# A change to a kernel

A Trainium2 kernel in raw Bass. Each change is traced through the code before it is run; then its result is given, and at the end why.

## The inputs

From the reference program:

~~~python
D_MODEL = 1024
BATCH = 1
SEQ = 512
DEPTH = 2
DEC_BATCH = 8
DEC_SEQ = 8
PAST_LEN = 256
PAGE_SIZE = 128
D_MIX = D_MODEL
D_CONV = D_MIX // 4
N_HEADS = 8
HEAD_DIM = 64
N_KV = 2
GROUP = N_HEADS // N_KV
D_ATT = N_HEADS * HEAD_DIM
D_POOL = D_MIX - D_CONV - D_ATT
N_POOL = 4
POOL_GD = D_POOL // N_POOL
POOL_WINDOWS = (2, 4, 8, 16)
POOL_MAX = 16
CONV_W = 31
L_BLK = 64
TOP_N = 16
WINDOW = 512
Q_BLOCK = 128
DEC_Q_BLOCK = 1
FORCE = 1e4
NEG = -1e30
TINY = 1e-30
ATT_SCALE = HEAD_DIM ** -0.5
D_FF = 2816
N_EXPERTS = 8
TOP_K = 2
D_FF_E = 1408
ALPHA = (2 * DEPTH) ** 0.25
BETA = (8 * DEPTH) ** -0.25
LN_EPS = 1e-5
OFF_GLU = 2 * D_CONV
OFF_Q = OFF_GLU + D_ATT
OFF_KC = OFF_Q + 2 * N_KV * HEAD_DIM
OFF_KS = OFF_KC + 2 * N_KV * HEAD_DIM
OFF_KW = OFF_KS + 2 * N_KV * HEAD_DIM
OFF_GATE = OFF_KW + 3 * N_HEADS
D_IN = OFF_GATE + D_POOL
IN_SPLITS = (OFF_GLU, OFF_Q, OFF_KC, OFF_KS, OFF_KW, OFF_GATE)
kernel_name = 'hymba_conv_nsa_pool_deepnorm_step'
~~~

The reference program's inputs, by name, type and shape:

~~~text
x_prompt: float32 [1, 512, 1024]
x_sample: float32 [8, 8, 1024]
cache_cmp_kv: float32 [2, 20, 128, 2, 2, 64]
cache_slc_kv: float32 [2, 20, 128, 2, 2, 64]
cache_swa_kv: float32 [2, 8, 256, 2, 2, 64]
state_conv: float32 [2, 8, 30, 256]
state_pool: float32 [2, 8, 15, 256]
page_table: int32 [8, 2]
ln_in_g: float32 [1024]
ln_in_b: float32 [1024]
w_in: float32 [2, 1024, 2072]
b_in: float32 [2, 2072]
conv_dw_w: float32 [2, 31, 256]
conv_dw_b: float32 [2, 256]
conv_ln_g: float32 [2, 256]
conv_ln_b: float32 [2, 256]
conv_pw_w: float32 [2, 256, 256]
conv_pw_b: float32 [2, 256]
cmp_pe: float32 [2, 2, 64, 64]
cmp_w: float32 [2, 2, 4096, 64]
pool_w: float32 [2, 4, 64, 64]
pool_scale: float32 [2, 256]
w_out: float32 [2, 1024, 1024]
b_out: float32 [2, 1024]
ln1_g: float32 [2, 1024]
ln1_b: float32 [2, 1024]
ln2_g: float32 [2, 1024]
ln2_b: float32 [2, 1024]
ffn_w_gu: float32 [1, 1024, 5632]
ffn_w_dn: float32 [1, 2816, 1024]
moe_w_router: float32 [1, 1024, 8]
moe_b_router: float32 [1, 8]
moe_w_gu: float32 [1, 8, 1024, 2816]
moe_w_dn: float32 [1, 8, 1408, 1024]
~~~

## The kernel

This version passes the check below. Parts that the changes do not touch are left out, as marked.

~~~python
import concourse.bass as bass
import numpy as np
from concourse import mybir
from contextlib import ExitStack
F32 = mybir.dt.float32
F32R = mybir.dt.float32r
I32 = mybir.dt.int32
ALU = mybir.AluOpType
ACT = mybir.ActivationFunctionType
AX = mybir.AxisListType
P = 128
D = 1024
KD = D // P
SEQ, NB, TB = 512, 8, 8
# ... lines 15 to 29 left out
DFF, DFE, NE = 2816, 1408, 8
NFC = DFF // 256
NEC = 6
CH = 128
ROWS = 2 * TOK
NT = NE + ROWS // CH
# ... lines 36 to 50 left out
PAR, NPAR = columns([("bin", 17), ("cw", 2 * CW), ("cb", 2), ("clg", 2), ("clb", 2), ("pwb", 2), ("psc", 2),
                     ("bo", KD), ("g1", KD), ("b1", KD), ("g2", KD), ("b2", KD)])
CON, NCON = columns([("ident", P), ("invw", 2), ("invt", 2 * PW), ("hmask", NH),
                     ("cbias", 4 * NKV * GRP * NBP), ("spast", PAST), ("snew", NPAIR * NS), ("scmp", NPAIR * NBLK)])
MCON, NMCON = columns([("ustrict", P), ("ones", P), ("rev", NE), ("iota", NE), ("task", NE * NT), ("iota1", P), ("rb", NE)])
def schedule():
    out = [("lm", "lnc"), ("lv", "act")]
    for l in range(DEPTH):
        out += [(f"{n}.{l}", "dve" if n[0] == "a" else "act") for key in ("glu", "kcks", "kwp") for n in TILES[key]]
        out += [(f"gate.{l}", "act"), (f"cmp0.{l}", "dve"), (f"q0.{l}", "act"), (f"q1.{l}", "act"), (f"q2.{l}", "act")]
        out += [(f"cm.{l}", "lnc"), (f"q3.{l}", "act")]
        out += [(f"vt{t}.{l}", "act") for t in range(5)] + [(f"cvar.{l}", "act")]
        out += [(f"cmp1.{l}", "dve"), (f"pm0.{l}", "act"), (f"pm1.{l}", "act"), (f"vct.{l}", "act"), (f"gs.{l}", "dve")]
        out += [(f"pw{c}.{l}", "act") for c in range(2)]
        out += [(f"o{m}.{l}", "dve") for m in range(KD)]
        out += [(f"lm1.{l}", "lnc"), (f"lv1.{l}", "act")]
        if l == 0:
            for c in range(NFC + 1):
                if c < NFC:
                    out += [(f"fg0.{c}", "act"), (f"fu0.{c}", "dve"), (f"fg1.{c}", "act"), (f"fu1.{c}", "dve")]
                if c > 0:
                    out += [(f"fd{m}.{c - 1}", "dve") for m in range(KD)]
            out += [("lm2", "lnc"), ("lv2", "act")]
        else:
            out += [("rl", "act"), ("rt", "dve"), ("ht0", "act"), ("ht1", "act"), ("rk", "dve")] + [(f"ht{t}", "act") for t in range(2, 5)]
    return out
def in_order(eng, own):
    counts = {}
    def done(ins, event=own, start=0):
        ins.then_inc(event, 1)
        counts[id(event)] = counts[id(event)] + 1 if id(event) in counts else 1
        eng.wait_ge(event, start + counts[id(event)])
    return done
def program(nc, a):
    sched = schedule()
    ZI = {name: n for n, (name, _) in enumerate(sched)}
    ctx = ExitStack()
    with ctx:
        def sb(name, width, rows=P, dt=F32):
            return ctx.enter_context(nc.sbuf_tensor(name, [rows, width], dt))
        def in_place_of_next(name, width):
            with nc.sbuf_tensor(name, [P, width], F32R) as t:
                return t
        DHI = in_place_of_next("down_high", 4096)
        INHI = in_place_of_next("in_high", KD * TOK)
        H = sb("h", KD * TOK)
        MHI = in_place_of_next("mixed_high", KD * TOK)
        X = sb("x", KD * TOK)
        HHI = in_place_of_next("h_high", KD * TOK)
        YT = sb("yt", KD * TOK)
        INLO = in_place_of_next("in_low", KD * TOK)
        WHI = in_place_of_next("w_high", 4096)
        WR = [sb("w0", 4096)]
        WMID = in_place_of_next("w_middle", 4096)
        WR.append(sb("w1", 4096))
        WLO = in_place_of_next("w_low", 4096)
        WR.append(sb("w2", 4096))
        HLO = in_place_of_next("h_low", KD * TOK)
        QA = sb("qarena", 5 * D)
        KVZ = sb("kvz", 4 * TOK)
        GHI = in_place_of_next("hidden_high", 4096)
        CA = sb("carena", 4096)
        VG = sb("vtok", 5 * 280)
        UE = sb("uext", 2 * (UP + NB * US))
        GLO = in_place_of_next("hidden_low", KD * TOK)
        PA = sb("parena", 5632)
        DLB = in_place_of_next("down_low", 4096)
        BIAS = sb("bias", NH * SEQ)
        PAR_ = sb("par", DEPTH * NPAR + 2 * KD)
        CON_ = sb("con", NCON)
        MEAN = sb("mean", P)
        MEANC = sb("meanc", P)
        CCT = sb("cct", 2 * NBLK)
        VC = sb("vc", P, rows=NBLK)
        PC = sb("pc", 2 * NBLK)
        CBD = sb("cblocks", NKV * NBP)
        SM = sb("sm", 96)
# ... lines 128 to 134 stand in the diff
        h = H[:, :].rearrange("p (k n) -> p k n", k=KD)
        x = X[:, :].rearrange("p (k n) -> p k n", k=KD)
        yt = YT[:, :].rearrange("p (k n) -> p k n", k=KD)
        conv = X[:, 0:2 * TOK].rearrange("p (c n) -> p c n", c=2)
        sig = X[:, 2 * TOK:4 * TOK].rearrange("p (c n) -> p c n", c=2)
        pooled = sig
        ext = X[:, 4 * TOK:4 * TOK + 2 * EXT].rearrange("p (c n) -> p c n", c=2)
        gT = X[0:24, 4 * TOK + 2 * EXT:5 * TOK + 2 * EXT]
        wgate = X[:, 5 * TOK + 2 * EXT:5 * TOK + 2 * EXT + 192].rearrange("p (k n) -> p k n", k=KD)
        gx = YT[0:24, 4 * EXT + 96:4 * EXT + 96 + NPAIR * P]
        win_a = YT[:, 0:2 * EXT].rearrange("p (c n) -> p c n", c=2)
        win_b = YT[:, 2 * EXT:4 * EXT].rearrange("p (c n) -> p c n", c=2)
        qp = QA[:, 0:GRP * SEQ].rearrange("p (j n) -> p j n", j=GRP)
        qs = QA[:, NKV * GRP * SEQ:].rearrange("p (a b r) -> p a b r", a=NPAIR, b=2)
        kvz = KVZ[:, :].rearrange("p (k n) -> p k n", k=4)
        kc_rows = CA[:, 0:2 * TOK].rearrange("p (c n) -> p c n", c=2)
        cpair = CA[:, :].rearrange("p (s w b g n) -> p s w b g n", s=2, w=2, b=2, g=NPG)
        vg = VG[:, :].rearrange("p (t n) -> p t n", t=5)
        ue = UE[:, :].rearrange("p (c n) -> p c n", c=2)
        cmpt = PA[:, 0:2 * (NBLK + 1) * LB].rearrange("p (c b g l) -> p c b g l", c=2, g=NKV, l=LB // 2)
        pr = [ap.rearrange("p (j n) -> p j n", j=GRP)
              for ap in (PA[:, 0:2048], PA[:, 2048:4096], X[:, 4 * TOK:4 * TOK + 2048], X[:, 0:2048])]
        pcmp = [PC[:, NBLK * i:NBLK * (i + 1)] for i in range(2)]
        ptr = PA[:, 4096:5632].rearrange("p (s n) -> p s n", s=3)
        MIXED = (0, 1, 6, 7, 2, 3, 4, 5)
        tiles = lambda t: t[:, :].rearrange("p (k n) -> p k n", k=KD)
        h_parts = tiles(HHI), tiles(HLO)
        in_parts = tiles(INHI), tiles(INLO)
        in_at = [(WR[1], WMID, 512 + D * i) for i in range(3)] + [(WR[2], WLO, 3 * D)]
        in_raw = [raw[:, at:at + D] for raw, _, at in in_at]
        in_w_low = [low[:, at:at + D] for _, low, at in in_at]
        in_w_high = [WLO[:, D * i:D * (i + 1)] for i in range(3)]
        gate_parts = [WMID[:, 3584 + 192 * i:3584 + 192 * (i + 1)].rearrange("p (k n) -> p k n", k=KD) for i in range(2)]
        cmpw = QA[:, 2048:4096].rearrange("p (l e) -> p l e", e=HD)
        mixed_parts = tiles(MHI), tiles(GLO)
        hid_parts = tuple(t[:, 0:4 * TOK].rearrange("p (s k n) -> p s k n", s=2, k=2) for t in (GHI, GLO))
        hid = PA[:, 5 * TOK:6 * TOK]
        piece_raw = [WR[1][:, D * i:D * (i + 1)] for i in range(4)]
        piece_parts = [(WHI[:, D * i:D * (i + 1)], WLO[:, D * i:D * (i + 1)]) for i in range(4)]
        silu = PA[:, 4 * TOK:5 * TOK]
        sq = PA[:, 5 * TOK:7 * TOK].rearrange("p (s n) -> p s n", s=2)
        hsum = PA[:, 8 * TOK:9 * TOK]
        std = PA[:, 7 * TOK:8 * TOK]
        poolw = CA[:, 2048:2048 + 2 * P].rearrange("p (c n) -> p c n", c=2)
        pww = CA[:, 2048 + 2 * P:2048 + 6 * P].rearrange("p (c n) -> p c n", c=2)
        cstd = CA[:, 2048 + 6 * P:2048 + 6 * P + TOK]
        csq = yt[:, 6:8, :]
        bias = BIAS[:, :].rearrange("p (h n) -> p h n", h=NH)
        cct = CCT[:, :].rearrange("p (c n) -> p c n", c=2)
        ident = CON_[:, 0:P]
        cbias = CON_[:, CON["cbias"]:CON["cbias"] + 256].rearrange("p (i k n) -> p i k n", i=4, n=NBP)
        htok = QA[:, :].rearrange("p (t n) -> p t n", t=5)
        xg = PA[:, 0:D]
        first_rows = PA[:, 0:5 * P].rearrange("p (t n) -> p t n", t=5)
        x_parts = [GLO[:, D * (1 + i):D * (2 + i)].rearrange("p (k n) -> p k n", k=KD) for i in range(2)]
        up_high = MHI, HHI
        up_low = WHI, WMID, WLO
        DN_FREE = [3 - NEC, 4 - NEC, 2 - NEC, 0, 1, 5 - NEC]
        DOWN = [(0, 0), (1, 0), (2, 0), (0, 1), (1, 1), (3, 0)]
        dn_raw = [t[:, 2048 * i:2048 * (i + 1)] for t in (CA, BIAS) for i in range(2)]
        dn_low = [t[:, 2048 * i:2048 * (i + 1)] for t in (GHI, DLB) for i in range(2)]
        dn_high = [DHI[:, 2048 * i:2048 * (i + 1)] for i in range(2)]
        dn_wide = lambda c: 2 * D if c < NEC - 1 else D
        eh_parts = [t.rearrange("p (s k n) -> p s k n", s=2, k=2) for t in (GLO[:, 3 * D:3 * D + 512], MHI[:, 4096:4608])]
        esil = PA[:, 3584:4096].rearrange("p (s n) -> p s n", s=2)
        ehid = PA[:, 4096:4608].rearrange("p (s n) -> p s n", s=2)
        ysb = PA[:, 4608:5632]
        MC = KVZ[:, 0:NMCON]
        RT = KVZ[:, 640:1664]
        wrt = KVZ[:, 1664:1728].rearrange("p (k n) -> p k n", k=KD)
        ygat = [t[:, 2048 * i:2048 * (i + 1)].rearrange("p (w n) -> p w n", w=2) for t in (X, YT) for i in range(2)]
        xf = H[:, 0:2048].rearrange("p (s n) -> p s n", s=2)
        lnrow = UE[:, 0:D], VG[:, 0:D]
        stat = lambda n: lambda t, r: SM[0:r, 4 * (t % 2) + n:4 * (t % 2) + n + 1]
        ysum, center_by, square_sum, rstd = (stat(n) for n in range(4))
        squares_out = H[:, 2048:3072]
        zrow = BIAS[:, 0:D]
        logits = BIAS[0:NE, D:D + TOK]
# ... lines 213 to 217 left out
        def pair(name, rows=P):
# ... lines 219 to 226 left out
        def pieces(name, rows=slice(0, P)):
# ... lines 228 to 230 left out
        def ev(name):
            return ctx.enter_context(nc.semaphore(name))
# ... lines 233 to 235 left out
        w_loaded = [ctx.enter_context(nc.semaphore(f"w_loaded{i}")) for i in range(3)]
        d_loaded = [ctx.enter_context(nc.semaphore(f"d_loaded{i}")) for i in range(4)]
# ... lines 238 to 264 left out
        x_turned, xT_ready, e_full, e_silu, e_hid, eT_full, eT_ready, e_down, e_yout = (
            ctx.enter_context(nc.semaphore(n)) for n in ("x_turned", "xT_ready", "e_full", "e_silu", "e_hid", "eT_full",
# ... lines 267 to 323 left out
        def _(sp):
# ... lines 325 to 328 left out
            sp.dma_start(PT[:, :], a["page_table"]).then_inc(pt_in, 16)
            def load_in(l, i):
                n = l * IN_ALL + i
                if i >= 4:
                    sp.wait_ge(z_full, ZI[in_read[n - 4]] + 1)
                elif l == 1 and i == 0:
                    sp.wait_ge(z_full, ZI[f"fd{KD - 1}.{NFC - 1}"] + 1)
                sp.dma_start(in_raw[n % 4], a["w_in"][l, i]).then_inc(in_loaded[n % 4], 16)
            for i in range(4):
                load_in(0, i)
            sp.dma_start(BIAS[:, :], a["bias"]).then_inc(bias_in, 16)
            sp.wait_ge(pt_in, 16)
            page = [sp.value_load(PT[0:1, n:n + 1], min_val=0, max_val=a["cmp_pages"].shape[1] - 1) for n in range(NB * NPG)]
            def load_pair(l, n):
                if n >= 2:
                    sp.wait_ge(av_done, l * T_L + tiles_through(units.index(("sample", n - 2, None, 1))))
                elif n == 1:
                    sp.wait_ge(z_full, ZI[f"pw1.{l}"] + 1)
                for b in range(2):
                    for g in range(NPG):
                        sp.dma_start(cpair[:, n % 2, 0, b, g, :],
                                     a["slc_pages"][l, bass.ds(page[(2 * n + b) * NPG + g], 1), :, :].rearrange("a p n -> (a p) n")
                                     ).then_inc(pair_in[n % 2], 16)
                sp.dma_start(cpair[:, n % 2, 1], a["swa_pairs"][l, n]).then_inc(pair_in[n % 2], 16)
            def load_piece(l, p):
                if p >= 4:
                    sp.wait_ge(w_low, p - 3)
                if p == pieces_start[l]:
                    sp.wait_ge(z_full, ZI[f"cmp1.{l}"] + 1)
                    sp.wait_ge(h_whole, KD * (l + 1))
                sp.dma_start(piece_raw[p % 4], a["split_w"][p]).then_inc(piece_in[p % 4], 16)
            for l in range(DEPTH):
                for i in range(4 if l == 1 else 0):
                    load_in(l, i)
                sp.wait_ge(in_h_low, KD * (l + 1))
                load_in(l, 4)
                load_in(l, 5)
                sp.dma_start(wgate, a["w_gate"][l]).then_inc(states_in, 16)
                for c in range(2):
                    sp.dma_start(ext[:, c, EP:].rearrange("p (b n) -> p b n", b=NB)[:, :, 0:PW - 1],
                                 a["state_pool"][l, :, c]).then_inc(states_in, 16)
                if l == 1:
                    sp.wait_ge(conv_done, 2)
                    sp.wait_ge(out_state, 16 * 8)
                for c in range(2):
                    sp.dma_start(ue[:, c, UP:].rearrange("p (b n) -> p b n", b=NB)[:, :, 0:CW - 1],
                                 a["state_conv"][l, :, c]).then_inc(states_in, 16)
                sp.dma_start(QA[:, 2048:4096], a["cmp_w"][l, :, 0:2048]).then_inc(cmp_in, 16)
                for i in range(6, 10):
                    load_in(l, i)
                    for b in range(2 * i - 12, 2 * i - 10):
                        for g in range(NPG):
                            at = NBP + b * NBS + g * (PAGE // LB)
                            sp.dma_start(cmpt[:, :, at:at + PAGE // LB],
                                         a["cmp_pages"][l, bass.ds(page[b * NPG + g], 1)].rearrange("a p c n -> (a p) c n")
                                         ).then_inc(pages_in, 16)
                sp.dma_start(cmpt[:, :, NBLK], a["pe"][l]).then_inc(pages_in, 16)
                load_in(l, 10)
                sp.dma_start(poolw, a["pool_w"][l]).then_inc(mixw_in, 16)
                sp.dma_start(pww, a["pw_w"][l]).then_inc(mixw_in, 16)
                for i in range(11, IN_ALL):
                    load_in(l, i)
                sp.wait_ge(z_full, ZI[f"cmp0.{l}"] + 1)
                sp.dma_start(QA[:, 2048:4096], a["cmp_w"][l, :, 2048:4096]).then_inc(cmp_in, 16)
                sp.wait_ge(kc_spread, 8 * (l + 1))
                sp.wait_ge(out_kv, 16 * 6 * (l + 1))
                load_pair(l, 0)
                sp.dma_start(a["out_past"][l], a["swa_cache"][l, :, TB:PAST, :]).then_inc(out_past, 16)
                load_pair(l, 1)
                load_pair(l, 2)
                for p in range(pieces_start[l], pieces_start[l] + 4):
                    load_piece(l, p)
                load_pair(l, 3)
                for p in range(pieces_start[l] + 4, pieces_end[l]):
                    load_piece(l, p)
            sp.wait_ge(out_kv, 16 * 12)
            sp.wait_ge(av_done, T_L * DEPTH)
            sp.dma_start(MC[:, 0:MCON["rb"]], a["mcon"]).then_inc(moe_in, 16)
# ... lines 407 to 413 stand in the diff
                at = slice(0, 1) if t is None else bass.ds(e, 1)
# ... lines 415 to 428 stand in the diff
            load_down(None, 0, None)
            load_down(None, 1, None)
            sp.wait_ge(z_full, ZI["ht4"] + 1)
            sp.wait_ge(xd_zero, 32)
            load_down(None, 2, None)
            sp.wait_ge(out_state, 16 * 16)
# ... lines 435 to 442 stand in the diff
                load_up(e, 4, t)
# ... lines 444 to 456 stand in the diff
                sp.dma_start(a["out_y"][t * P:t * P + r, :], xf[0:r, t % 2, :]).then_inc(out_y[t % 2], 16)
            sp.wait_ge(out_y[0], 16 * 3)
            sp.wait_ge(out_y[1], 16 * 2)
            sp.wait_ge(out_past, 16 * DEPTH)
            sp.wait_ge(out_kv, 16 * 12)
            sp.wait_ge(out_state, 16 * 16)
        @block.gpsimd
        def _(pool):
            done = in_order(pool, pool_own)
            done(nc.gpsimd.memset(MEAN[:, :], 1.0 / D))
            done(nc.gpsimd.memset(MEANC[:, :], 1.0 / (2 * P)), ones_set)
            done(nc.gpsimd.memset(ue[:, :, 0:CW - 1], 0.0))
            done(nc.gpsimd.memset(SM[:, :], 0.0))
            done(nc.gpsimd.memset(CBD[:, :], 0.0))
            done(nc.gpsimd.memset(QA[:, NKV * GRP * SEQ:], 0.0), qz_zeroed)
            pool.wait_ge(consts_in, 32)
            for l in range(DEPTH):
                pool.wait_ge(states_in, 16 * 5 * (l + 1))
                for c in range(2):
                    pool.wait_ge(z_free["dve"], freed(f"a{c}.{l}"))
                    pool.dma_start(a["out_conv_p"][l, c], ue[:, c, SEQ:UP]).then_inc(out_state, 16)
                    pool.dma_start(a["out_conv_s"][l, c],
                                   ue[:, c, UP:].rearrange("p (b n) -> p b n", b=NB)[:, :, TB:US]).then_inc(out_state, 16)
                    pool.wait_ge(z_free["act"], freed(f"p{c}.{l}"))
                    pool.dma_start(a["out_pool_p"][l, c], ext[:, c, SEQ:EP]).then_inc(out_state, 16)
                    pool.dma_start(a["out_pool_s"][l, c],
                                   ext[:, c, EP:].rearrange("p (b n) -> p b n", b=NB)[:, :, TB:ES]).then_inc(out_state, 16)
                if l == 0:
                    pool.wait_ge(z_full, ZI[f"fu1.{NFC - 1}"] + 1)
                    done(nc.gpsimd.memset(QA[:, NKV * GRP * SEQ:], 0.0), qz_zeroed)
            pool.wait_ge(av_done, T_L * DEPTH)
            done(nc.gpsimd.memset(zrow, 0.0), zeros_set)
            pool.dma_start(x_dram[ROWS:ROWS + CH, :], zrow).then_inc(xd_zero, 16)
            pool.dma_start(y_dram[ROWS:ROWS + CH, :], zrow).then_inc(xd_zero, 16)
            pool.wait_ge(slot_ready, 1)
            for t in range(5):
                r = P if t < 4 else NS
                pool.wait_ge(z_free["act"], freed(f"ht{t}"))
                for k in range(2):
                    pool.indirect_dma_start(x_dram[:, :], bass.IndirectOffsetOnAxis(SLOT[0:r, 2 * t + k:2 * t + k + 1], 0),
                                            htok[0:r, t, :], None).then_inc(scattered, 16)
            pool.wait_ge(scattered, 160)
            pool.wait_ge(xd_zero, 32)
            pool.wait_ge(task_ready, 1)
            T = pool.value_load(TASK[0:1, 2 * NT:2 * NT + 1], min_val=NE, max_val=NT)
            pool.wait_ge(ln_out, LN_ALL)
            pool.sem_inc(ysb_free, 2)
            with pool.Fori(1, T) as t:
                pool.wait_ge(x_turned, t)
                nxt = pool.value_load(TASK[0:1, bass.ds(t + NT, 1)], min_val=0, max_val=ROWS)
                pool.dma_start(xg, x_dram[bass.ds(nxt, CH), :]).then_inc(x_loaded, 16)
                pool.wait_ge(e_yout, t + 1)
                row = pool.value_load(TASK[0:1, bass.ds(t + (NT - 1), 1)], min_val=0, max_val=ROWS)
                pool.dma_start(y_dram[bass.ds(row, CH), :], ysb).then_inc(y_stored, 16)
                pool.wait_ge(y_stored, t * 16)
                pool.sem_inc(ysb_free, 1)
            pool.wait_ge(x_turned, T)
            nxt = pool.value_load(TASK[0:1, bass.ds(T + NT, 1)], min_val=0, max_val=ROWS)
            pool.dma_start(xg, x_dram[bass.ds(nxt, CH), :]).then_inc(x_loaded, 16)
            def gather(t):
                r = P if t < 4 else NS
                for k in range(2):
                    pool.indirect_dma_start(ygat[t % 4][0:r, k, :], None, y_dram[:, :],
                                            bass.IndirectOffsetOnAxis(SLOT[0:r, 2 * t + k:2 * t + k + 1], 0)
                                            ).then_inc(y_gathered[t % 4], 16)
            pool.wait_ge(y_last, 16)
            pool.wait_ge(last_split, 1)
            for t in range(4):
                gather(t)
            pool.wait_ge(combined, 1)
            gather(4)
        @block.scalar
        def _(act):
            done = in_order(act, act_own)
            def wait_z(name):
                act.wait_ge(z_full, ZI[name] + 1)
            def free_z(ins):
                done(ins, z_free["act"])
            def squares(lm, src, K, sq_):
                i, before = ln_before[lm]
                for k in range(K):
# ... lines 538 to 540 left out
                    done(nc.scalar.activation(sq_[:, k % 2, :], src[:, k, :], ACT.Square), ln_squared)
# ... lines 542 to 544 left out
            def affine(lm, src, dst, K, gname, bname, l, func):
                before = ln_before[lm][1]
                for k in range(K):
                    act.wait_ge(ln_scaled, before + k + 1)
                    g, b = par(gname, l, k), par(bname, l, k)
                    done(nc.scalar.activation(dst[:, k, :], src[:, k, :], func, bias=b, scale=g), ln_out)
            def deviations(lm, lv, src):
                squares(lm, src, KD, sq)
                deviation(lv, std)
            def shifted(lm, src, dst, b):
                for k in range(KD):
                    act.wait_ge(ln_scaled, ln_before[lm][1] + k + 1)
                    done(nc.scalar.activation(dst[:, k, :], src[:, k, :], ACT.Identity, bias=b(k)), ln_out)
            def norm(lm, lv, src, dst, b):
                deviations(lm, lv, src)
                shifted(lm, src, dst, b)
# ... lines 561 to 583 left out
            for l in range(DEPTH):
# ... lines 585 to 628 left out
                for a_ in range(NPAIR):
                    src = gT[:, SEQ + 2 * TB * a_:SEQ + 2 * TB * (a_ + 1)].rearrange("p (b n) -> p b n", b=2)
                    ins = nc.scalar.activation(gx[:, a_ * P:(a_ + 1) * P].rearrange("p (b h n) -> p b h n", b=2, h=NH),
                                               src.unsqueeze(2).to_broadcast([24, 2, NH, TB]), ACT.Copy)
# ... lines 633 to 683 left out
                def turned(copies):
# ... lines 685 to 688 left out
                    for i, (dst, src) in enumerate(copies(n)):
                        ins = nc.scalar.activation(dst, src, ACT.Copy)
# ... lines 691 to 767 left out
            free_z(nc.scalar.activation(flat(logits), pair("rl", NE), ACT.Copy))
            for t in range(5):
# ... lines 770 to 772 left out
                if t == 2:
                    act.wait_ge(route_masks, 1)
                    done(nc.scalar.activation(RT[:, 360:365], RT[:, 365:370], ACT.Exp), gate_exp)
                free_z(nc.scalar.activation(htok[0:r, t, :].rearrange("p (a n) -> p a n", a=2), PS[0:r, b:b + 2, :], ACT.Copy))
            rows = x_parts[0].rearrange("p (a k) n -> p a (k n)", a=2)
            def up_split_high(t, c, parts=(0, 1)):
                k_ = NWC + c
                wide = 4096 if c < NEC - 1 else 2048
                act.wait_ge(w_loaded[k_ % 3], t * (16 * NEC // 3) + 16 * (k_ // 3 + 1))
                for i in parts:
                    half = slice(i * wide // 2, (i + 1) * wide // 2)
# ... lines 784 to 788 left out
            T = act.value_load(TASK[0:1, 2 * NT:2 * NT + 1], min_val=1, max_val=NT)
            with act.Fori(0, T) as t:
# ... lines 791 to 797 left out
                def down_split_high(c):
                    slot, nth = DOWN[c]
                    per_task = 32 if slot < 2 else 16
                    act.wait_ge(d_loaded[slot], t * per_task + 16 * (nth + 1))
                    act.wait_ge(e_down, t * NEC + (c + 1))
                    nc.scalar.activation(dn_high[c % 2][:, 0:dn_wide(c)], dn_raw[slot][:, 0:dn_wide(c)], ACT.Copy).then_inc(dn_high_ready, 1)
# ... lines 804 to 827 left out
            act.wait_ge(e_down, T * NEC + 2)
            act.wait_ge(ysb_free, T + 1)
            nc.scalar.activation(ysb.rearrange("p (a n) -> p a n", a=2), PS[:, 6:8, :], ACT.Copy).then_inc(e_yout, 1)
            row = act.value_load(TASK[0:1, bass.ds(T + (NT - 1), 1)], min_val=0, max_val=ROWS)
            act.wait_ge(e_yout, T + 1)
# ... lines 833 to 840 left out
        def _(dve):
# ... lines 842 to 847 left out
            def center(lm, src, K):
                wait_z(lm)
                for k in range(K):
                    done(V.tensor_tensor(flat(src[:, k, :]), flat(src[:, k, :]), pair(lm), ALU.subtract), ln_centered)
            def scale(lv, src, K, std_):
                dve.wait_ge(z_free["act"], freed(lv))
                done(V.reciprocal(std_, std_))
                for k in range(K):
                    done(V.tensor_tensor(src[:, k, :], src[:, k, :], std_, ALU.mult), ln_scaled)
            def add_up(src, k):
                if k > 0:
                    first = src[:, 0, :] if k == 1 else hsum
                    ins = V.tensor_tensor(hsum, first, src[:, k, :], ALU.add)
# ... lines 861 to 868 left out
            def norm(lm, lv, src, g, l=None):
                center(lm, src, KD)
# ... lines 871 to 874 left out
                for k in range(KD):
                    done(V.scalar_tensor_tensor(out=src[:, k, :], in0=src[:, k, :], scalar=g(k), in1=std,
# ... lines 877 to 884 left out
            for l in range(DEPTH):
# ... lines 886 to 909 left out
                for c in range(2):
                    views = [(conv[:, c, 0:SEQ], lambda k: ue[:, c, k:k + SEQ]),
                             (samples(conv[:, c, SEQ:TOK]), lambda k: samples(ue[:, c, UP:])[:, :, k:k + TB])]
                    for out_, src in views:
                        done(V.tensor_scalar(out_, src(0), par("cw", l, c * CW), par("cb", l, c), ALU.mult, ALU.add))
                    for k in range(1, CW):
                        for i, (out_, src) in enumerate(views):
                            ins = V.scalar_tensor_tensor(out=out_, in0=src(k), scalar=par("cw", l, c * CW + k), in1=out_,
# ... lines 918 to 1131 left out
                                split_low(l, pieces_of[f"fg{m}", c] + 4)
                                split_low(l, pieces_of[f"fu{m}", c] + 4)
                        if c > 0:
                            for m in range(KD):
                                wait_z(f"fd{m}.{c - 1}")
                                if c == 1:
                                    dve.wait_ge(ln_out, ln_done("lm1.0"))
                                    free_z(V.scalar_tensor_tensor(out=flat(x[:, m, :]), in0=flat(h[:, m, :]), scalar=ALPHA,
                                                                  in1=pair(f"fd{m}.{c - 1}"), op0=ALU.mult, op1=ALU.add))
                                else:
                                    free_z(V.tensor_tensor(flat(x[:, m, :]), flat(x[:, m, :]), pair(f"fd{m}.{c - 1}"), ALU.add))
                                if c == NFC:
                                    add_up(x, m)
                            for k in range(2):
                                split_low(l, pieces_of[k, c - 1] + 4)
                    norm("lm2", "lv2", x, lambda k: par("g2", 0, k), 1)
            dve.wait_ge(moe_in, 32)
            mc = lambda name: MC[:, MCON[name]:MCON[name] + NE]
            cols = lambda i: RT[:, 40 * i:40 * i + 40].rearrange("p (t e) -> p t e", e=NE)
            each = lambda i: RT[:, 320 + 5 * i:325 + 5 * i]
            wide = lambda ap: ap.unsqueeze(2).to_broadcast([P, 5, NE])
            rev = mc("rev").unsqueeze(1).to_broadcast([P, 5, NE])
            lg, a1, a2, tmp, rank = (cols(i) for i in range(5))
            m1, m2, r1, ex, g1, g2, nd = each(0), each(1), each(2), each(8), each(3), each(4), each(9)
            dve.wait_ge(moe_rb, 16)
            done(V.memset(RT[:, :], 0.0))
            wait_z("rt")
            bk = z_pair("rt")
            done(V.tensor_tensor(lg[:, 0:4, :], PS[:, bk, 0:32].rearrange("p (t e) -> p t e", e=NE),
                                      mc("rb").unsqueeze(1).to_broadcast([P, 4, NE]), ALU.add))
            free_z(V.tensor_tensor(lg[0:NS, 4, :], PS[0:NS, bk, 32:40], MC[0:NS, MCON["rb"]:MCON["rb"] + NE], ALU.add))
            for a_, m in ((a1, m1), (a2, m2)):
                done(V.tensor_reduce(m, lg, AX.X, ALU.max))
                done(V.tensor_tensor(tmp, lg, wide(m), ALU.is_equal))
                done(V.tensor_tensor(tmp, tmp, rev, ALU.mult))
                done(V.tensor_reduce(r1, tmp, AX.X, ALU.max))
                done(V.tensor_tensor(a_, tmp, wide(r1), ALU.is_equal))
                if a_ is a1:
                    done(V.scalar_tensor_tensor(out=lg, in0=a1, scalar=-BIG, in1=lg, op0=ALU.mult, op1=ALU.add))
            done(V.memset(RT[NS:P, 72:80], 0.0))
            done(V.memset(RT[NS:P, 112:120], 0.0))
            done(V.tensor_tensor(nd, m2, m1, ALU.subtract))
            done(V.tensor_tensor(tmp, a1, a2, ALU.add), route_masks)
            wait_z("rk")
            bk = z_pair("rk")
            cnt, key = RT[:, 200:208], each(5)
            free_z(V.tensor_copy(RT[:, 160:208], PS[:, bk, 0:48]))
            done(V.scalar_tensor_tensor(out=key, in0=rank[:, :, 0], scalar=1.0, in1=tmp[:, :, 0], op0=ALU.add, op1=ALU.mult))
            iota1 = MC[:, MCON["iota1"]:MCON["iota1"] + P]
            for t in range(5):
                done(V.tensor_scalar(first_rows[:, t, :], iota1, key[:, t:t + 1], None, ALU.is_equal), first_picked)
            def before(dst, src, at):
                s0, s1 = RT[:, at:at + 12], RT[:, at + 12:at + 24]
                done(V.tensor_copy(s0[:, 5:12], src[:, 0:7]))
                done(V.tensor_tensor(s1[:, 4:12], s0[:, 4:12], s0[:, 3:11], ALU.add))
                done(V.tensor_tensor(s0[:, 4:12], s1[:, 4:12], s1[:, 2:10], ALU.add))
                done(V.tensor_tensor(dst, s0[:, 4:12], s0[:, 0:8], ALU.add))
            offs = RT[:, 408:416]
            before(offs, cnt, 420)
            done(V.tensor_tensor(rank, rank, offs.unsqueeze(1).to_broadcast([P, 5, NE]), ALU.add))
            for k, a_ in enumerate((a1, a2)):
                done(V.tensor_tensor(tmp, a_, rank, ALU.mult))
                done(V.tensor_reduce(r1, tmp, AX.X, ALU.add))
                ins = V.tensor_copy(SLOT[:, :].rearrange("p (t k) -> p t k", k=2)[:, :, k], r1)
                (done(ins, slot_ready) if k else done(ins))
            nch, cb, ce, hit = RT[:, 450:458], RT[:, 458:466], RT[:, 466:474], RT[:, 474:482]
            done(V.memset(nch, 1.0))
            for m in range(1, -(-TOK // CH)):
                done(V.tensor_scalar(hit, cnt, float(m * CH), None, ALU.is_gt))
                done(V.tensor_tensor(nch, nch, hit, ALU.add))
            before(cb, nch, 490)
            done(V.tensor_tensor(ce, cb, nch, ALU.add))
            tb = lambda i: RT[0:1, 520 + NT * NE * i:520 + NT * NE * (i + 1)].rearrange("p (t e) -> p t e", e=NE)
            over = lambda ap: ap[0:1, :].unsqueeze(1).to_broadcast([1, NT, NE])
            tk = MC[0:1, MCON["task"]:MCON["task"] + NE * NT].rearrange("p (t e) -> p t e", e=NE)
            ind, sel = tb(0), tb(1)
            done(V.tensor_tensor(ind, tk, over(cb), ALU.is_ge))
# ... lines 1209 to 1221 stand in the diff
            done(V.reciprocal(g1, g2))
            done(V.tensor_tensor(g2, g1, ex, ALU.mult))
            T = dve.value_load(TASK[0:1, 2 * NT:2 * NT + 1], min_val=1, max_val=NT)
            def up_split_low(t, c, parts=(0, 1)):
                k_ = NWC + c
                wide = 4096 if c < NEC - 1 else 2048
                for i in parts:
                    half = slice(i * wide // 2, (i + 1) * wide // 2)
                    dve.wait_ge(up_high_ready, t * (2 * NEC) + (2 * c + i + 1))
                    V.tensor_tensor(up_low[k_ % 3][:, half], WR[k_ % 3][:, half], up_high[c % 2][:, half].bitcast(F32),
                                    ALU.subtract).then_inc(up_low_ready, 1)
            def x_split_low(t):
                dve.wait_ge(x_high, t + 1)
                V.tensor_tensor(x_parts[1].rearrange("p (a k) n -> p a (k n)", a=2), PS[:, 0:2, :],
                                x_parts[0].rearrange("p (a k) n -> p a (k n)", a=2).bitcast(F32), ALU.subtract).then_inc(xT_ready, 1)
            up_split_low(0, 0)
            x_split_low(0)
            with dve.Fori(0, T) as t:
                loop = in_order(dve, dve_loop)
                def hidden_low(c):
                    k = 2 if c < NEC - 1 else 1
                    hi, lo = (part[:, c % 2, 0:k, :] for part in eh_parts)
                    dve.wait_ge(eT_high_ready, t * NEC + (c + 1))
                    loop(V.tensor_tensor(lo, PS[:, 4 + c % 2, 0:k * P].rearrange("p (k n) -> p k n", k=k), hi.bitcast(F32), ALU.subtract), eT_ready, t * NEC)
                def down_split_low(c):
                    raw, low, high = (w[:, 0:dn_wide(c)] for w in (dn_raw[DOWN[c][0]], dn_low[DOWN[c][0]], dn_high[c % 2]))
                    dve.wait_ge(dn_high_ready, t * NEC + (c + 1))
                    V.tensor_tensor(low, raw, high.bitcast(F32), ALU.subtract).then_inc(dn_low_ready, 1)
                for c in range(NEC):
                    n = 256 if c < NEC - 1 else P
                    if c + 1 < NEC:
                        up_split_low(t, c + 1)
                    else:
                        up_split_low(t + 1, 0, (0,))
                        down_split_low(c - 1)
                    dve.wait_ge(e_silu, t * NEC + (c + 1))
                    if c >= 2:
                        dve.wait_ge(eT_full, t * NEC + (c - 1))
                    loop(V.tensor_tensor(ehid[:, c % 2, 0:n], esil[:, c % 2, 0:n], PS[:, 2 + c % 2, n:2 * n], ALU.mult), e_hid, t * NEC)
                    if c > 0:
                        hidden_low(c - 1)
                        if c + 1 < NEC:
                            down_split_low(c - 1)
                hidden_low(NEC - 1)
                down_split_low(NEC - 1)
                x_split_low(t + 1)
                up_split_low(t + 1, 0, (1,))
            done(V.memset(SM[:, 88:89], 0.0), last_split)
            dve.wait_ge(lnrow_in, 32)
            def combine(t):
                r = P if t < 4 else NS
                y = htok[0:r, t, :]
                dve.wait_ge(y_gathered[t % 4], 32 * (t // 4 + 1))
                done(V.scalar_tensor_tensor(out=y, in0=ygat[t % 4][0:r, 0, :], scalar=g1[0:r, t:t + 1], in1=y, op0=ALU.mult, op1=ALU.add))
                done(V.scalar_tensor_tensor(out=y, in0=ygat[t % 4][0:r, 1, :], scalar=g2[0:r, t:t + 1], in1=y, op0=ALU.mult, op1=ALU.add,
                                            accum_out=ysum(t, r)))
                done(V.tensor_scalar(center_by(t, r), ysum(t, r), -1.0 / D, None, ALU.mult), combined)
            def finish(t):
                r = P if t < 4 else NS
                y = xf[0:r, t % 2, :]
                dve.wait_ge(dev_ready, t + 1)
                done(V.reciprocal(rstd(t, r), rstd(t, r)))
                if t >= 2:
                    dve.wait_ge(out_y[t % 2], 16 * (t // 2))
                done(V.scalar_tensor_tensor(out=y, in0=htok[0:r, t, :], scalar=center_by(t, r), in1=lnrow[0][0:r, :], op0=ALU.add, op1=ALU.mult))
                done(V.scalar_tensor_tensor(out=y, in0=y, scalar=rstd(t, r), in1=lnrow[1][0:r, :], op0=ALU.mult, op1=ALU.add), fin_ready)
            for t in range(5):
                combine(t)
                if t > 0:
                    finish(t - 1)
            finish(4)
        @block.tensor
        def _(pe):
            M = nc.tensor.matmul
            def take(name):
                n = ZI[name]
                if n >= 4:
# ... lines 1299 to 1313 left out
            def means(lm, src, K, mean):
                product(lm, [(mean[:, :], src[:, k, :]) for k in range(K)])
# ... lines 1316 to 1554 left out
            product("rl", [(wrt[:, k, :], h[:, k, :]) for k in range(KD)], rows=NE, normed=ln_before["lm1.1"][1])
# ... lines 1556 to 1563 left out
            for t in range(5):
                r = P if t < 4 else NS
                last = nc.tensor.transpose(PS[0:r, b, NE * t:NE * (t + 1)], logits[:, t * P:t * P + r], ident[0:NE, 0:NE])
# ... lines 1567 to 1571 left out
            masks = RT[:, 120:160].rearrange("p (t e) -> p t e", e=NE)
            ustrict, ones = MC[:, MCON["ustrict"]:MCON["ustrict"] + P], MC[:, MCON["ones"]:MCON["ones"] + P]
            M(PS[:, b, 0:5 * NE], ustrict, RT[:, 120:160], start=True, stop=False, skip_group_check=True)
            for j in range(5):
                last = M(PS[:, b, NE * (j + 1):6 * NE].rearrange("p (t e) -> p t e", e=NE), ones,
                         masks[:, j, :].unsqueeze(1).to_broadcast([P, 5 - j, NE]), start=False, stop=(j == 4), skip_group_check=True)
# ... lines 1578 to 1590 left out
            T = pe.value_load(TASK[0:1, 2 * NT:2 * NT + 1], min_val=1, max_val=NT)
# ... lines 1592 to 1597 left out
            with pe.Fori(0, T) as t:
# ... lines 1599 to 1646 left out
def constants():
# ... lines 1648 to 1664 left out
    pos = (np.arange(4)[:, None] * P + p[None, :]).T
# ... lines 1666 to 1685 left out
    mcon[:, MCON["rev"]:MCON["rev"] + NE] = NE - np.arange(NE)
    mcon[:, MCON["iota"]:MCON["iota"] + NE] = np.arange(NE)
    mcon[:, MCON["iota1"]:MCON["iota1"] + P] = 1 + np.arange(P)
    mcon[:, MCON["task"]:MCON["task"] + NT * NE] = np.repeat(np.arange(NT), NE)
    return bias.astype(f), con.astype(f), mcon[:, 0:MCON["rb"]].astype(f)
def layout(v):
    out = {}
    tok = np.concatenate([v["x_prompt"].reshape(SEQ, D), v["x_sample"].reshape(NS, D)])
    rows = lambda w: np.ascontiguousarray(w.reshape(-1, P, w.shape[-1]).transpose(1, 0, 2))
    out["xt"] = rows(np.ascontiguousarray(tok.T))
# ... lines 1696 to 1741 left out
    col = lambda a: a.reshape(-1, P).T
# ... lines 1743 to 1753 left out
    out["rb_row"] = v["moe_b_router"].reshape(1, NE)
# ... lines 1755 to 1769 left out
    rows = kv.reshape(DEPTH, 3, 2, NKV, HD, TOK).transpose(1, 0, 5, 2, 3, 4)
# ... lines 1771 to 1778 left out
~~~

## The check

Each version is built for the chip and then run in the instruction-level simulator with its race detector on. The run must end, and the outputs must be finite and agree with the reference within bounds. A version can fail by a data race, a semaphore race, a deadlock, NaN or inf, wrong values, a read of memory that it has not written, or a refusal by the build. The simulator fills memory that was never written with NaN and refuses most reads of bytes that still belong to an earlier tile.

## Change 1, to the kernel above

~~~diff
--- before.py
+++ after.py
@@ -128,7 +128,7 @@
         BQ = sb("bq", 4 * DEPTH)
         PT = sb("pages", NB * NPG, rows=1, dt=I32)
         SLOT = sb("slot", 10, dt=I32)
-        TASK = sb("task", 2 * NT + 1, rows=1, dt=I32)
+        TASK = sb("task", 2 * NT + 2, rows=1, dt=I32)
         PS = ctx.enter_context(nc.psum_tensor("ps", [P, 8, 512], F32))
         x_dram = nc.dram_tensor("sorted_rows", [ROWS + CH, D], F32).ap()
         y_dram = nc.dram_tensor("expert_rows", [ROWS + CH, D], F32).ap()
@@ -407,7 +407,7 @@
             sp.dma_start(wrt, a["w_router"]).then_inc(moe_in, 16)
             sp.dma_start(MC[:, MCON["rb"]:MCON["rb"] + NE], a["rb_row"].broadcast_to([P, NE])).then_inc(moe_rb, 16)
             sp.wait_ge(z_full, ZI["o7.1"] + 1)
-            def load_up(e, c, t):
+            def load_up(e, c, t, rows=P):
                 k = NWC + c
                 slot = WR[k % 3]
                 wide = 4096 if c < NEC - 1 else 2048
@@ -415,14 +415,14 @@
                 src = a["moe_gu"][at, c] if c < NEC - 1 else a["moe_gu_last"][at]
                 if t is not None:
                     sp.wait_ge(e_full, t * NEC + (c + 1))
-                sp.dma_start(slot[:, 0:wide], src.rearrange("a p n -> (a p) n")).then_inc(w_loaded[k % 3], 16)
-            def load_down(e, c, t):
+                sp.dma_start(slot[0:rows, 0:wide], src.rearrange("a p n -> (a p) n")[0:rows]).then_inc(w_loaded[k % 3], 16)
+            def load_down(e, c, t, rows=P):
                 slot, nth = DOWN[c]
                 at = slice(0, 1) if t is None else bass.ds(e, 1)
                 src = a["moe_dn"][at, c]
                 if t is not None:
                     sp.wait_ge(e_down, t * NEC + (DN_FREE[c] + 1 + 2))
-                sp.dma_start(dn_raw[slot][:, 0:dn_wide(c)], src.rearrange("a p n -> (a p) n")[:, 0:dn_wide(c)]).then_inc(d_loaded[slot], 16)
+                sp.dma_start(dn_raw[slot][0:rows, 0:dn_wide(c)], src.rearrange("a p n -> (a p) n")[0:rows, 0:dn_wide(c)]).then_inc(d_loaded[slot], 16)
             load_up(None, 0, None)
             load_up(None, 1, None)
             load_up(None, 2, None)
@@ -435,8 +435,8 @@
             for i in range(2):
                 sp.dma_start(lnrow[i], a["ln_rows"][i:i + 1, :].broadcast_to([P, D])).then_inc(lnrow_in, 16)
             sp.wait_ge(task_ready, 1)
-            T = sp.value_load(TASK[0:1, 2 * NT:2 * NT + 1], min_val=1, max_val=NT)
-            with sp.Fori(0, T) as t:
+            final = sp.value_load(TASK[0:1, 2 * NT + 1:2 * NT + 2], min_val=NE - 1, max_val=NT - 1)
+            def loads(t, rows):
                 e = sp.value_load(TASK[0:1, bass.ds(t, 1)], min_val=0, max_val=NE - 1)
                 e_next = sp.value_load(TASK[0:1, bass.ds(t + 1, 1)], min_val=0, max_val=NE - 1)
                 load_up(e, 3, t)
@@ -444,13 +444,16 @@
                 load_down(e, 5, t)
                 load_up(e, 5, t)
                 load_down(e, 3, t)
-                load_up(e_next, 0, t + 1)
+                load_up(e_next, 0, t + 1, rows)
                 load_down(e, 4, t)
-                load_up(e_next, 1, t + 1)
-                load_up(e_next, 2, t + 1)
-                load_down(e_next, 0, t + 1)
-                load_down(e_next, 2, t + 1)
-                load_down(e_next, 1, t + 1)
+                load_up(e_next, 1, t + 1, rows)
+                load_up(e_next, 2, t + 1, rows)
+                load_down(e_next, 0, t + 1, rows)
+                load_down(e_next, 2, t + 1, rows)
+                load_down(e_next, 1, t + 1, rows)
+            with sp.Fori(0, final) as t:
+                loads(t, P)
+            loads(final, 1)
             for t in range(5):
                 r = P if t < 4 else NS
                 sp.wait_ge(fin_ready, t + 1)
@@ -1209,13 +1212,14 @@
             done(V.tensor_tensor(sel, tk, over(ce), ALU.is_lt))
             done(V.tensor_tensor(ind, ind, sel, ALU.mult))
             done(V.tensor_tensor(sel, ind, over(mc("iota")), ALU.mult))
-            num = RT[0:1, 800:800 + 2 * NT + 1]
+            num = RT[0:1, 800:800 + 2 * NT + 2]
             done(V.tensor_reduce(num[:, 0:NT], sel, AX.X, ALU.add))
             done(V.tensor_tensor(sel, tk, over(cb), ALU.subtract))
             done(V.scalar_tensor_tensor(out=sel, in0=sel, scalar=float(CH), in1=over(offs), op0=ALU.mult, op1=ALU.add))
             done(V.tensor_tensor(sel, sel, ind, ALU.mult))
             done(V.tensor_reduce(num[:, NT:2 * NT], sel, AX.X, ALU.add))
             done(V.tensor_copy(num[:, 2 * NT:2 * NT + 1], ce[0:1, NE - 1:NE]))
+            done(V.tensor_scalar(num[:, 2 * NT + 1:2 * NT + 2], ce[0:1, NE - 1:NE], -1.0, None, ALU.add))
             done(V.tensor_copy(TASK[:, :], num), task_ready)
             dve.wait_ge(gate_exp, 1)
             done(V.tensor_scalar(g2, ex, 1.0, ALPHA, ALU.add, ALU.mult))
~~~

### Trace

1. The diff, in order.
- `TASK` grows from `2 * NT + 1` to `2 * NT + 2` int32 on one row.
- `load_up` and `load_down` gain `rows=P`. It restricts the partitions of both the SBUF destination (`WR`, `dn_raw`) and the DRAM source. `w_loaded` and `d_loaded` still rise by 16.
- SP reads `final` from `TASK[2*NT+1]` in place of `T`. The loop body becomes `loads(t, rows)`.
- The six prefetches for `t + 1` take `rows`. `Fori(0, final)` uses `P`, then `loads(final, 1)` runs once.
- On the Vector engine `num` widens by one, and one `tensor_scalar` adds -1 to `ce[NE-1]`.

2. Sizes. TOK is 512 + 64 = 576, so ROWS = 1152 and NT = 8 + 9 = 17. `TASK` is now 36 entries, 4 bytes more than before. `num` is `RT[0:1, 800:836]`, and `RT` has 1024 columns. `tb(1)` ends at 520 + 2*136 = 792, so the table scratch does not meet `num`. The new column is 835, and apart from `num` itself and the memset of `RT[:, :]` no printed slice of `RT` reaches it. The copy `TASK[:, :]` from `num` is 36 to 36.

3. Who writes column 835 before it is read? The new `tensor_scalar(num[:, 35:36], ce[0:1, 7:8], -1.0, None, ALU.add)` does. Its neighbours are the copy of `ce` into column 34 and the copy into `TASK`. The Trainium skill's Vector page says the pipeline drain does not make a same-engine read-after-write safe. Here `done` increments and waits after the instruction, so both `ce` (written earlier through `done`) and column 835 have landed. The operand is SBUF fp32, one partition, with an immediate; the one-operation form with `None` is also used for `is_gt`. The added increment goes to the engine's own event with its own count. `task_ready` is still raised once, on the last copy, so SP reads a complete table.

4. Is `final` inside its declared bounds? `nch` starts at 1.0 for each of eight experts, so T is at least 8 and `final` at least 7 = NE-1. Over 1152 rows in chunks of 128, T is at most 8 + 9 = 17, so `final` is at most 16 = NT-1. These are small integers and exact in fp32. The conversion to int32 is that of the other entries.

5. Loop trips. With T = 17, the old code ran t = 0..16. The new code runs t = 0..15 with full rows, then `loads(16, 1)`. With T = 8 it is 0..6, then 7. The first trip loads chunks 3, 4, 5 of task 0 and then chunks 0, 1, 2 of task 1, with `rows = P`. A middle trip, t = 5, loads task 6's first chunks in full. The trip `final - 1` loads the last task's chunks 0, 1, 2 in full. In `loads(final, 1)` the calls for chunks 3, 4, 5 and down 3, 4, 5 pass no `rows`, so they default to 128. Every real task therefore gets all its weights.

6. Does the peeled call issue legal indices? `bass.ds(final + 1, 1)` is at most 17, inside 36. For T = 17 entry 17 is the first row number, `offs` of the first expert, which is 0. For smaller T the unused task entries are 0, because `ind` is 0 past `ce`. The values match those of the former last trip, and both bounds accept 0. Register expressions in waits and slices already occur as `T * NEC + 2` and `bass.ds(T + NT, 1)`.

7. Semaphore totals. In one trip each `w_loaded` gets two loads = 32, matching `t * (16 * NEC // 3)` = 32t. `d_loaded` 0 and 1 get 32, and 2 and 3 get 16, matching `per_task`. Does a one-partition DMA still reach 16? The Trainium skill's DMA page says that with k = 1 engine the sequencer writes the other 15 immediately and the last arrives with the data. The full 16 still means landed. Could those early 15 satisfy a wait meant for an earlier load? For chunk 0 of task T, the `e_full` threshold is T*6 + 1, against (T-1)*6 + 4 for chunk 3 in the same slot. The sites of the `e_full` increments are left out, but the thresholds and issue order are unchanged. The next wait needs a full multiple, so 15 cannot stand in for a missing load.

8. Who consumes the short prefetch? Vector runs `up_split_low(t + 1, 0, (0,))` and `(1,)` in the last trip, after the Scalar split. Both read `WR[k % 3]` on all 128 partitions, while the new DMA fills only row 0. Rows 1..127 hold what chunk 3 of the last task left: a full 4096-wide load, then `up_low` written in place. Never-written memory is excluded, and the values are finite differences of weights.

9. Name question: `WHI`, `WMID` and `WLO` share the bytes of `WR[0..2]` through `in_place_of_next`. Rows 1..127 were last written under the low-part name and are now read under the raw name. Would the reader meet another tile's data? Both tensors are deliberate views of one address range, and `WR` is the tensor whose allocation stays live. `WR` rows were also written in full under their own name by the chunk 3 load. Whether a check keeps ownership by the last writer's name is not shown in the printed lines. This is the most exposed read and closes only on that footing.

10. Ordering of these stale rows: Vector writes chunk 3's low part, then PE reads it. SP's `e_full` wait for chunk 0 of task T precedes the DMA, and `w_loaded` brings Scalar behind it. The chain does not depend on how many rows the DMA writes. The later in-place low write follows `up_high_ready`.

11. Can the garbage reach an output? The split goes to `MHI` and `up_low` as chunk 0 of task T. The printed loops end at t = T-1. `MHI` shares bytes with `X`, where `ygat` later lands; gathers wait for `last_split` and write all rows that `combine` reads. Down chunks 0..2 of task T are split by nobody, since `down_split_low` uses only task t. The lines of PE's loop are left out; a real task T does not exist.

12. Weighing. Counts, bounds, indices and real weight loads all hold. The riskiest new access is the full-partition read of `WR[k % 3]` after the one-row load. It is closed by the earlier full load of chunk 3 and by the result being unused. The remaining doubt is an ownership refusal on the aliased names. The forecast is a pass, with that refusal as the main alternative.

Verdict before the run: it passes the check (chance of passing: 66 in 100).

### Result

The version read memory that it had not written, or went out of bounds.

~~~text
RuntimeError: Attempt to read data for sbuf tensor w0 (id: 15) accessed memory that's potentially conflicting with
  - w_high (line 92, 
~~~

## Trying a fix

Step 9 names this read: w0 is `WR[0]`, w_high is `WHI`, allocated at line 92, where the message is cut. `load_up(e_next, 0, t + 1, rows)` leaves rows 1 to 127 holding chunk 3's low parts. The splits read all 128, so chunk 0 needs its full load.

~~~diff
--- before.py
+++ after.py
@@ -445,5 +445,5 @@
                 load_up(e, 5, t)
                 load_down(e, 3, t)
-                load_up(e_next, 0, t + 1, rows)
+                load_up(e_next, 0, t + 1)
                 load_down(e, 4, t)
                 load_up(e_next, 1, t + 1, rows)
~~~

The default `rows=P` rewrites every byte of `WR[0]` before the last trip's splits read it. The printed Vector code splits only chunk 0 of task `t + 1`, so the other five prefetches can stay one row. Waits and increments keep their counts, and no space is added. The main risk is a left-out Scalar or Tensor line that touches another short prefetch; the matching split counts make that unlikely. A pass is expected. Chance of passing: 88 in 100.

The patched version failed with a semaphore race.

~~~text
SemaphoreRace: The program ends on core 0 but no engine of the core is ordered after these semaphore increments. Wait for each on core 0 before the program ends (a plain Pool drain also waits for Pool's own DMAs):
  semaphore $101 w_loaded1: SP (I-921) (incremented it to 400)
  semaphore $102 w_loaded2: SP (I-929) (incremented it to 400)
  semaphore $103 d_loaded0: SP (I-935) (incremented it to 400)
  semaphore $104 d_loaded1: SP (I-949) (incremented it to 400)
  semaphore $105 d_loaded2: SP (I-943) (incremented it to 208)
~~~

### A second try, on top of the first

The first fault is gone: the run now gets past the w0 read and reaches the end. There the check names five counts that no engine is ordered after. With `final` = 11, a trip adds 32 and the first load 16, so `w_loaded[1]`, `w_loaded[2]`, `d_loaded[0]` and `d_loaded[1]` end at 12 * 32 + 16 = 400, and `d_loaded[2]` at 12 * 16 + 16 = 208. These belong to the five prefetches still cut by `loads(final, 1)`. Full-height loads were likely ordered through later `out_y` stores on the same 16 rings. By the Trainium skill's DMA page, a DMA on fewer engines has SP write the missing increments, outside those rings. SP, which holds `final`, has to wait for the five totals.

~~~diff
--- before.py
+++ after.py
@@ -455,4 +455,7 @@
                 loads(t, P)
             loads(final, 1)
+            for loaded in (w_loaded[1], w_loaded[2], d_loaded[0], d_loaded[1]):
+                sp.wait_ge(loaded, final * 32 + 48)
+            sp.wait_ge(d_loaded[2], final * 16 + 32)
             for t in range(5):
                 r = P if t < 4 else NS
~~~

For `final` = 11 the waits ask for 400 and 208, exactly the totals in the message, so each counts every increment of its semaphore. All the loads are issued earlier on SP, and nothing that they need comes after the waits, so no deadlock follows. `w_loaded[0]` and `d_loaded[3]` were not named and stay as they are. The remaining risk is a register expression or a later fault hidden so far; a pass is expected. Chance of passing: 88 in 100.

The patched version passed the check.

The run confirms that the stale read is gone and that the five totals satisfy the end check; no wait was tested alone, and the patched version was not run on a chip. The two patches together cure both faults, giving up one of the six shortened prefetches. `loads(final, 1)` is now followed by waits that hold back the `out_y` stores; they could stand with the closing waits. That the short loads use fewer engines, and that increments written by SP are the ones left uncovered, remains unshown. SP also did not have to be the one to wait: any engine ordered after the five totals before the end would do.

## Why change 1 failed

Two rules decide the case. By the check's statement, most reads of bytes that still belong to an earlier tile are refused, and here the read was refused even though its result is discarded. Before the change, the full chunk 0 load renewed all 128 partitions after the low part had been written in place. The first reader is likely Scalar's `up_split_high`, since Vector's `up_split_low` waits for `up_high_ready`.

By the second message, some engine has to be ordered after every DMA's semaphore increment before the program ends. In the printed lines nobody waits for the last trip's other prefetches. The full-height loads were probably covered by the later `out_y` stores: the Trainium skill's DMA page says that a completion increment lands after every earlier write from its engine. The message shows that no engine was ordered after the short loads; why the stores did not cover them is not printed.

By the printed loops a chip would likely be unharmed by the stale bytes, which are finite and are read only as weights of a task that does not exist.

The trace in hindsight. Step 9 asked the right question about `WHI` over `WR[0]`, then closed it with "`WR` rows were also written in full under their own name by the chunk 3 load". That write is older than the low part written over it.

It left open whether ownership goes by the last writer's name; the message names `w_high`, the name under which the low part was written. Step 8 had dismissed the full-partition read as finite stale data, which answers NaN but not ownership. Step 12 repeated that closure.

Step 7 asked whether the early increments could satisfy a wait too soon. Its reason that "15 cannot stand in for a missing load" is too weak, since 15 early increments can complete a count that an earlier load has only partly raised; what must keep the two loads apart is the `e_full` wait. It did not ask who is ordered after the last increments, and the first try's forecast missed this too. Step 7 also took one partition to mean k = 1, while the Trainium skill's DMA page picks k from the slowest dimension that is not size 1. The runs do not print k.

To carry over. When a load into a buffer that is overwritten in place under an alias is cut to fewer partitions, compare those partitions with every later read, including reads whose results are discarded. For most reads, the last name written on each remaining byte decides whether this check accepts the read. For every DMA's semaphore increment, those of a prefetch that nobody uses included, also find what is ordered after it before the program ends.
